# A change to a kernel

A Trainium2 kernel in Tile. Each change is traced through the code before it is run; then its result is given, and at the end why.

## The inputs

From the reference program:

~~~python
D_MODEL = 1024
BATCH = 1
SEQ = 256
DEPTH = 2
DEC_BATCH = 8
DEC_SEQ = 1
PAST_LEN = 2048
PAGE_SIZE = 128
D_MIX = D_MODEL
SSD_W = D_MIX // 2
SSD_HEAD_DIM = 64
SSD_H = SSD_W // SSD_HEAD_DIM
SSD_N = 64
SSD_G = 2
SSD_CONV_W = 4
SSD_CONV_DIM = SSD_W + 2 * SSD_G * SSD_N
CHUNK = 128
RWKV_W = D_MIX // 4
RWKV_N = 64
RWKV_H = RWKV_W // RWKV_N
W_LORA = 32
A_LORA = 32
G_LORA = 64
RWKV_FEAT = 3 * RWKV_W + W_LORA + A_LORA + G_LORA
RWKV_GN_EPS = RWKV_N * 1e-5
GLA_W = D_MIX - SSD_W - RWKV_W
GLA_H = 4
GLA_DV = GLA_W // GLA_H
GLA_DK = GLA_DV // 2
GK_LORA = 16
GATE_NORMALIZER = 16.0
IN_SIZES = (SSD_W, SSD_CONV_DIM, SSD_H, RWKV_FEAT, GLA_H * GLA_DK, GLA_H * GLA_DK, GLA_W, GK_LORA, GLA_W)
IN_DIM = SSD_W + SSD_CONV_DIM + SSD_H + RWKV_FEAT + 2 * GLA_H * GLA_DK + GLA_W + GK_LORA + GLA_W
F_DENSE = ((8 * D_MODEL // 3 + 127) // 128) * 128
N_EXPERTS = 8
TOP_K = 2
F_EXPERT = D_MODEL
N_DENSE = (DEPTH + 1) // 2
N_MOE = DEPTH // 2
LN_EPS = 1e-5
RMS_EPS = 1e-6
~~~

The reference program's inputs, by name, type and shape:

~~~text
x_prompt: float32 [1, 256, 1024]
x_sample: float32 [8, 1, 1024]
c_prompt: float32 [1, 1024]
c_sample: float32 [8, 1024]
state_ssd: float32 [2, 8, 8, 64, 64]
state_ssd_conv: float32 [2, 8, 3, 768]
state_rwkv: float32 [2, 8, 4, 64, 64]
state_rwkv_shift: float32 [2, 8, 896]
state_gla: float32 [2, 8, 4, 32, 64]
w_ada: float32 [2, 1024, 6144]
b_ada: float32 [2, 6144]
w_in: float32 [2, 1024, 2968]
w_out: float32 [2, 1024, 1024]
ssd_conv_w: float32 [2, 4, 768]
ssd_conv_b: float32 [2, 768]
ssd_dt_bias: float32 [2, 8]
ssd_a_log: float32 [2, 8]
ssd_d: float32 [2, 8]
ssd_norm_g: float32 [2, 512]
rwkv_mu: float32 [2, 896]
rwkv_w0: float32 [2, 256]
rwkv_w2: float32 [2, 32, 256]
rwkv_a0: float32 [2, 256]
rwkv_a2: float32 [2, 32, 256]
rwkv_g2: float32 [2, 64, 256]
rwkv_k_k: float32 [2, 256]
rwkv_k_a: float32 [2, 256]
rwkv_r_k: float32 [2, 4, 64]
rwkv_ln_g: float32 [2, 256]
rwkv_ln_b: float32 [2, 256]
gla_w_gk2: float32 [2, 16, 128]
gla_b_gk: float32 [2, 128]
gla_norm_g: float32 [2, 64]
ln_mix_g: float32 [2, 1024]
ln_mix_b: float32 [2, 1024]
ln_ffn_g: float32 [2, 1024]
ln_ffn_b: float32 [2, 1024]
ffn_w_gate: float32 [1, 1024, 2816]
ffn_w_up: float32 [1, 1024, 2816]
ffn_w_down: float32 [1, 2816, 1024]
moe_router: float32 [1, 1024, 8]
moe_w_gate: float32 [1, 8, 1024, 1024]
moe_w_up: float32 [1, 8, 1024, 1024]
moe_w_down: float32 [1, 8, 1024, 1024]
~~~

## The kernel

This version passes the check below. Parts that the changes do not touch are left out, as marked.

~~~python
import numpy as np
import concourse.bass as bass
import concourse.tile as tile
from concourse import mybir
F32 = mybir.dt.float32
F32R = mybir.dt.float32r
U32 = mybir.dt.uint32
AF = mybir.ActivationFunctionType
OP = mybir.AluOpType
AX = mybir.AxisListType
PSUM = bass.MemoryType.PSUM
L, D, T, NB = 2, 1024, 256, 8
TT = T + NB
ALPHA = (2.0 * L) ** 0.25
FD, NE, FE = 2816, 8, 1024
NFD = FD // 128
RW0 = 1288
IN_TILES = (
    [[(RW0 + 768, 128)], [(1280, 8), (None, 24), (2696, 16)]]
    + [[(RW0 + c, 128)] for c in (256, 384, 0, 128, 512, 640)]
    + [[(512 + c, 128)] for c in range(0, 768, 128)]
    + [[(2184 + c, 128)] for c in range(0, 512, 128)]
    + [[(c, 128)] for c in range(0, 512, 128)]
    + [[(2712 + c, 128)] for c in range(0, 256, 128)])
PCOLS = {}
_at = 0
for _n, _w in [("b_ada", 48), ("lnm_g", 8), ("lnm_b", 8), ("lnf_g", 8), ("lnf_b", 8),
               ("conv_w", 24), ("conv_b", 6), ("norm_g", 4), ("ssd_d", 4), ("mu", 7),
               ("w0", 2), ("a0", 2), ("kk", 2), ("ka", 2), ("rk", 2), ("rlg", 2), ("rlb", 2),
               ("bgk", 1), ("glag", 1), ("dtb", 1), ("alog", 1),
               ("lora", 256), ("gk2", 128)]:
    PCOLS[_n] = (_at, _w)
    _at += _w
NP_ = _at
LV = (64, 32, 16, 8, 4, 2, 1)
CCOLS = {}
_at = 0
for _n, _w in [("ident", 128), ("blk", 128), ("mrw", 256), ("lt", 7 * 128), ("lm1", 128),
               ("causal", 128), ("ids", 64),
               ("lsc", 2), ("scn", 256), ("iota", 128)]:
    CCOLS[_n] = (_at, _w)
    _at += _w
NC_ = _at
def _constants():
    c = np.zeros((128, NC_), np.float32)
    i = np.arange(128)
    p, f = i[:, None], i[None, :]
    def put(name, a):
        o, w = CCOLS[name]
        c[: a.shape[0], o:o + w] = a.reshape(a.shape[0], w)
    put("ident", (p == f).astype(np.float32))
    put("blk", (p // 64 == f // 64).astype(np.float32))
    same = p // 64 == f // 64
    put("mrw", np.stack([same & (p < f), same & (p <= f)], 1).astype(np.float32))
    lt = [(p // (2 * b) == f // (2 * b)) & (p // b % 2 == 0) & (f // b % 2 == 1) for b in LV]
    put("lt", np.stack(lt, 1).astype(np.float32))
    put("lm1", lt[-1].T.astype(np.float32))
    put("causal", (p <= f).astype(np.float32))
    put("ids", (p % 64 == np.arange(64)[None, :]).astype(np.float32))
    lsc = np.where(p < 32, 1.0, np.where(p < 64, 0.0, 0.5))
    put("iota", np.broadcast_to(f, (128, 128)).astype(np.float32))
    put("lsc", np.concatenate([lsc, lsc], 1).astype(np.float32))
    put("scn", np.broadcast_to((np.arange(256) % 64 != 0).astype(np.float32), (128, 256)))
    return c
def _ft(v):
    v = np.asarray(v)
    v = v.reshape(v.shape[:-1] + (v.shape[-1] // 128, 128))
    return np.moveaxis(v, -1, 0)
def _pack(i):
# ... lines 70 to 74 left out
    cc = np.concatenate([i["c_prompt"], i["c_sample"]], 0)
# ... lines 76 to 81 left out
        at = 0
        for src, n in parts:
# ... lines 84 to 92 left out
    par = np.zeros((L, 128, NP_), f)
    def put(name, a):
        o, n = PCOLS[name]
        par[:, :, o:o + n] = np.moveaxis(a, 0, 1).reshape(L, 128, n)
# ... lines 97 to 129 left out
OUTS = {
# ... lines 131 to 135 left out
def _unpack(r):
# ... lines 137 to 149 left out
    return tuple(np.ascontiguousarray(a) for a in (
        y[:T][None], y[T:][:, None], p_ssd, p_conv, p_rwkv, p_shift, p_gla,
        o_ssd, o_conv, o_rwkv, o_shift, o_gla))
T2 = {"r": "sg ai gate k r v cs E1 E2 sq kk b k2 ka o ab xt x akt rbt rkt az bk nav q1 ah al hth htl xg",
      "d": "hh hl cv qk gv zs yh yl ea ath atl hk", "a": "adae"}
T1 = {"r": "lm le rt vt st gt vb", "d": "raw xb fs sq", "t": "w ends ee geg ed sm da dx ys rs8 lgt mx mf mi t8 posr cslot"}
TP = {"a": "ada adat", "d": "pj op fg fd eg0 ed",
      "r": "lo kn gr pa pb z p1 p2 p3 pn pr ph pg pc po sr sro gm gv gb fu eg1 ht sc"}
N2 = {"r": 22, "d": 16, "s": 10, "a": 1}
N1 = {"r": 6, "d": 3, "s": 14, "t": 16}
NP = {"a": 1, "d": 2, "r": 3, "s": 2}
def tag(table, name):
    for t, names in table.items():
        if name in names.split():
            return t
    return "s"
class Net:
    def __init__(self, nc, tc, I, O, stack):
        self.nc, self.tc, self.I, self.O = nc, tc, I, O
        p = lambda name, bufs, **k: stack.enter_context(tc.tile_pool(name=name, bufs=bufs, **k))
        self.cp = p("const", 1)
# ... lines 171 to 174 left out
        self.bp = p("big", 1)
        self.p2 = {t: p("f2" + t, n) for t, n in N2.items()}
        self.p1 = {t: p("f1" + t, n) for t, n in N1.items()}
# ... lines 178 to 183 left out
    def act(self, out, in_, func=AF.Copy, bias=0.0, scale=1.0):
        need = {AF.Exp: "natural_log_exp_and_others", AF.Ln: "natural_log_exp_and_others",
                AF.Silu: "silu_and_others", AF.Tanh: "silu_and_others"}.get(func)
        if need is not None and need != self.setname:
            pre = self.nc.scalar.preload_act_table_set(need)
            for a in self.acts:
                self.order(pre, a)
            self.acts, self.setname, self.pre = [], need, pre
        r = self.nc.scalar.activation(out, in_, func, bias=bias, scale=scale)
        if need is not None:
            self.order(r, self.pre)
            self.acts.append(r)
        return r
    def order(self, late, early):
        e = early.ins if hasattr(early, "ins") else early
        q = late.ins if hasattr(late, "ins") else late
        self.tc.add_manual_dep(q, e.name, mybir.DependencyInfo(
            mybir.DependencyClass.NoSync, mybir.DependencyReason.DATA), reason="table")
    def tt(self, out, a, b, op, e=None):
        return (e or self.nc.vector).tensor_tensor(out, a, b, op=op)
    def mul(self, out, a, b, e=None):
        return self.tt(out, a, b, OP.mult, e)
    def add(self, out, a, b, e=None):
        return self.tt(out, a, b, OP.add, e)
    def sub(self, out, a, b, e=None):
        return self.tt(out, a, b, OP.subtract, e)
    def ts(self, out, a, s1, op0, s2=None, op1=None, e=None):
        k = {} if op1 is None else {"op1": op1}
        return (e or self.nc.vector).tensor_scalar(out, a, s1, s2, op0=op0, **k)
    def stt(self, out, a, s, op0, b, op1):
        return self.nc.vector.scalar_tensor_tensor(out, a, s, b, op0=op0, op1=op1)
    def mm(self, out, lhsT, rhs, start=True, stop=True):
        return self.nc.tensor.matmul(out, lhsT, rhs, start=start, stop=stop)
    def f2(self, name, shape=None, dt=F32):
        self.n += 1
        t = tag(T2, name)
        return self.p2[t].tile(shape or [128, 2, TT], dt, tag="f2" + t, name=f"{name}_{self.n}")
    def f1(self, name, shape=None, dt=F32):
        self.n += 1
        t = tag(T1, name)
        return self.p1[t].tile(shape or [128, TT], dt, tag="f1" + t, name=f"{name}_{self.n}")
    def ps(self, name, shape=None):
        self.n += 1
        t = tag(TP, name)
        return self.pp[t].tile(shape or [128, 512], F32, tag="ps" + t, name=f"{name}_{self.n}")
    def tr(self, out, in_):
        k = in_.shape[0]
        return self.nc.tensor.transpose(out, in_, self.ident[:k, :k])
    def P(self, l, name, sl=slice(None)):
        o, w = PCOLS[name]
        return self.par[:, l, o:o + w][:, sl]
    def C(self, name):
        o, w = CCOLS[name]
        return self.cst[:, o:o + w]
    def block(self, src, n=1024):
        self.n += 1
        w = self.wp.tile([128, 1024], F32, tag="w", name=f"w_{self.n}")
        self.nc.sync.dma_start(w[:, :n], src)
        hi = self.hp.tile([128, 1024], F32R, tag="h", name=f"wh_{self.n}")
        lo = self.lp.tile([128, 1024], F32R, tag="l", name=f"wl_{self.n}")
        self.act(hi[:, :n], w[:, :n])
        self.sub(lo[:, :n], w[:, :n], hi[:, :n].bitcast(F32))
        return hi[:, :n], lo[:, :n]
    def mm3(self, ps, wh, wl, xh, xl, start, stop):
        self.mm(ps, wh, xh, start, False)
        self.mm(ps, wh, xl, False, False)
        self.mm(ps, wl, xh, False, stop)
    def split(self, hi, lo, x):
        self.act(hi, x)
        self.sub(lo, x, hi.bitcast(F32))
    def setup(self):
        nc, cp, I = self.nc, self.cp, self.I
        cs = cp.tile([128, 8, 9], F32, name="c_in")
        nc.scalar.dma_start(cs, I["c"])
        self.par = cp.tile([128, L, NP_], F32, name="par")
        nc.scalar.dma_start(self.par, I["par"].rearrange("l p n -> p l n"))
        self.cst = cp.tile([128, NC_], F32, name="cst")
        nc.scalar.dma_start(self.cst, I["cst"])
        self.x = self.bp.tile([128, 8, TT], F32, name="x")
        nc.scalar.dma_start(self.x, I["x"])
        self.ident = self.C("ident")
        self.onem = cp.tile([128, 128], F32, name="onem")
        nc.gpsimd.memset(self.onem, 1.0 / D)
        self.ones = cp.tile([128, 128], F32, name="ones")
        nc.gpsimd.memset(self.ones, 1.0)
        self.eps = cp.tile([128, 4], F32, name="eps")
        for k, v in enumerate((1e-5 / ALPHA ** 2, 1e-6, 64e-5, 1e-12)):
            nc.gpsimd.memset(self.eps[:, k:k + 1], v)
        self.half = cp.tile([128, L, 4], F32, name="half")
        o = PCOLS["w0"][0]
        self.ts(self.half, self.par[:, :, o:o + 4], 0.5, OP.mult)
        self.omu = cp.tile([128, L, 7], F32, name="omu")
        o = PCOLS["mu"][0]
        self.ts(self.omu, self.par[:, :, o:o + 7], -1.0, OP.mult, 1.0, OP.add)
        self.A = cp.tile([8, L], F32, name="A")
        for l in range(L):
            self.act(self.A[:, l:l + 1], self.P(l, "alog")[:8], AF.Exp)
        self.ts(self.A, self.A, -1.0, OP.mult)
        self.bada = cp.tile([128, L, 48], F32, name="bada")
        for j in range(6):
            self.ts(self.bada[:, :, j * 8:j * 8 + 8], self.par[:, :, j * 8:j * 8 + 8],
                    0.0 if j % 3 == 0 else 1.0, OP.add)
        self.mod = cp.tile([128, L, 6, 8, 9], F32, name="mod")
        e = cp.tile([128, 8, 9], F32, name="ce")
        self.act(e, cs, AF.Exp, scale=-1.0)
        self.ts(e, e, 1.0, OP.add)
        nc.vector.reciprocal(e, e)
        self.sc = cp.tile([128, 8, 32], F32, name="sc")
        nc.gpsimd.memset(self.sc, 0.0)
        self.mul(self.sc[:, :, :9], cs, e)
    def ada(self, l, j):
        for n in range(2):
            ps = self.ps("ada")
            for kq in range(4):
                self.n += 1
                w = self.ap.tile([128, 1024], F32, tag="wa", name=f"wa_{self.n}")
                self.nc.sync.dma_start(w, self.I["wada"][l, (j * 2 + n) * 4 + kq])
                for kc in range(2):
                    k = kq * 2 + kc
                    q = slice(k % 4 * 32, k % 4 * 32 + 32)
                    self.mm(ps[q], self.sc[:, k], w[:, kc * 512:kc * 512 + 512], k < 4, k >= 4)
            ev = self.f2("adae", [128, 512])
            self.act(ev, ps)
            pt = self.ps("adat", [128, 4, 4, 32])
            for c in range(4):
                self.tr(pt[:, c].rearrange("p a b -> p (a b)"), ev[:, c * 128:c * 128 + 128])
            m = self.mod[:, l, j, n * 4:n * 4 + 4, :]
            self.nc.vector.tensor_reduce(m, pt[:, :, :, :9].rearrange("p c h b -> p c b h"), axis=AX.X, op=OP.add)
            b = self.bada[:, l, j * 8 + n * 4:j * 8 + n * 4 + 4]
            self.add(m, m, b[:, :, None].to_broadcast([128, 4, 9]))
            if j % 3 == 2:
                self.ts(m, m, 1.0 / ALPHA, OP.mult)
    def modulate(self, l, j, keep=False):
        hs = []
        sh, sc = self.mod[:, l, j], self.mod[:, l, j + 1]
        for k in range(0, 8, 2):
            h = self.f2("hk" if keep else "h")
            for q in range(2):
                self.act(h[:, q, :T], self.x[:, k + q, :T], AF.Identity,
                         scale=sc[:, k + q, 0:1], bias=sh[:, k + q, 0:1])
            self.mul(h[:, :, T:], self.x[:, k:k + 2, T:], sc[:, k:k + 2, 1:])
            self.add(h[:, :, T:], h[:, :, T:], sh[:, k:k + 2, 1:])
            if keep:
                hs.append(h)
            else:
                hs.append((self.f2("hh", dt=F32R), self.f2("hl", dt=F32R)))
                self.split(hs[-1][0], hs[-1][1], h)
        return hs
    def stats(self):
        return self.ps("mu"), self.ps("e2")
    def residual(self, l, j, d, ps, st, last=True):
        g = self.mod[:, l, j, d]
        x = self.x[:, d]
        t = self.f1("rs8", [128, NB])
        self.mul(t[:, :NB], ps[:, T:TT], g[:, 1:])
        self.stt(x[:, :T], ps[:, :T], g[:, 0:1], OP.mult, x[:, :T], OP.add)
        self.add(x[:, T:], x[:, T:], t[:, :NB])
        if last:
            self.stat(d, st)
    def stat(self, d, st):
        x = self.x[:, d]
        sq = self.f1("sq")
        self.act(sq, x, AF.Square)
        self.mm(st[0][:, :TT], self.onem, x, start=d == 0, stop=d == 7)
        self.mm(st[1][:, :TT], self.onem, sq, start=d == 0, stop=d == 7)
    def rsqrt(self, out, in_, eps, scale=1.0):
        self.act(out, in_, AF.Ln, bias=eps, scale=scale)
        self.act(out, out, AF.Exp, scale=-0.5)
    def norm(self, l, st, g, b, out=None):
        mu = self.f2("mu2")
# ... lines 354 to 357 left out
        for k in range(0, 8, 2):
# ... lines 359 to 365 left out
            if out is not None:
                self.nc.sync.dma_start(out[:, k:k + 2], x)
    def tile_mm(self, ps, hi, lo, hs, ks=range(8)):
        ks = list(ks)
        for i, k in enumerate(ks):
            fs = slice(k * 128, k * 128 + 128)
            xh, xl = hs[k // 2]
            self.mm3(ps, hi[:, fs], lo[:, fs], xh[:, k % 2], xl[:, k % 2], i == 0, i == len(ks) - 1)
    def out_proj(self, l, y):
        st = self.stats()
        for d in range(8):
            hi, lo = self.block(self.I["wout"][l, d])
            ps = self.ps("op")[:, :TT]
            self.tile_mm(ps, hi, lo, y, (4, 5, 6, 7, 0, 1, 2, 3))
            self.residual(l, 2, d, ps, st)
        self.norm(l, st, self.P(l, "lnm_g"), self.P(l, "lnm_b"))
    def ffn(self, l, h):
        a = []
        for f in range(NFD):
            pg, pu = self.ps("fg")[:, :TT], self.ps("fu")[:, :TT]
            for m, ps in ((0, pg), (1, pu)):
                hi, lo = self.block(self.I["ffgu"][f, m])
                self.tile_mm(ps, hi, lo, h)
            if f % 2 == 0:
                a.append((self.f2("ah", dt=F32R), self.f2("al", dt=F32R)))
            s = self.f1("fs")
            self.act(s, pg, AF.Silu)
            self.mul(s, s, pu)
            self.split(a[-1][0][:, f % 2], a[-1][1][:, f % 2], s)
        st = self.stats()
        for d in range(8):
            ps = self.ps("fd")[:, :TT]
            for k0, n in ((0, 8), (8, 8), (16, 6)):
                hi, lo = self.block(self.I["ffd"][d][:, k0 * 128:(k0 + n) * 128], n * 128)
                for k in range(n):
                    f, fs = k0 + k, slice(k * 128, k * 128 + 128)
                    xh, xl = a[f // 2]
                    self.mm3(ps, hi[:, fs], lo[:, fs], xh[:, f % 2], xl[:, f % 2], f == 0, f == NFD - 1)
            self.residual(l, 5, d, ps, st)
        self.norm(l, st, self.P(l, "lnf_g"), self.P(l, "lnf_b"))
    def proj(self, l, i, h):
        hi, lo = self.block(self.I["win"][l, i])
        ps = self.ps("pj")[:, :TT]
        self.tile_mm(ps, hi, lo, h)
        return ps
    def mixer(self, l, h):
        nc = self.nc
        s_shift = self.cp.tile([128, 7, NB], F32, tag="sshift", name=f"sshift_{l}")
        nc.gpsimd.dma_start(s_shift, self.I["s_shift"][l])
        sho = self.cp.tile([128, 7, 9], F32, tag="sho", name=f"sho_{l}")
        mu, omu = self.P(l, "mu"), self.omu[:, l]
        def shifted(i, j, m):
            ps = self.proj(l, i, h)
            raw = self.f1("raw", [128, 1 + TT])
            nc.gpsimd.memset(raw[:, 0:1], 0.0)
            self.act(raw[:, 1:], ps)
            self.act(m, ps, scale=omu[:, j:j + 1])
            self.stt(m[:, :T], raw[:, :T], mu[:, j:j + 1], OP.mult, m[:, :T], OP.add)
            self.stt(m[:, T:], s_shift[:, j], mu[:, j:j + 1], OP.mult, m[:, T:], OP.add)
            nc.gpsimd.tensor_copy(sho[:, j], raw[:, T:T + 9])
        lm, e = self.f1("lm"), self.f1("le")
# ... lines 427 to 429 left out
        self.act(e, lm, AF.Tanh, scale=self.C("lsc")[:, 0:1])
# ... lines 431 to 433 left out
        sg, ai, gate = self.f2("sg"), self.f2("ai"), self.f2("gate")
        for r0, r1, dst, o in ((0, 32, sg, 0), (32, 64, ai, 2), (64, 128, gate, None)):
            for q in range(2):
                ps = self.ps("lo")[:, :TT]
# ... lines 438 to 447 left out
        R = self.rwkv_prep(l, k, sg, ai)
# ... lines 449 to 453 left out
        S = self.ssd_prep(l, dg)
        G = self.gla_prep(l, dg)
        o = self.rwkv(l, R, r, v)
        xc = self.conv(l, h)
        qk, gv = self.f2("qk"), self.f2("gv")
        for q in range(2):
            self.act(qk[:, q], self.proj(l, 14 + q, h), scale=32 ** -0.5 if q == 0 else 1.0)
        for q in range(2):
            self.act(gv[:, q], self.proj(l, 16 + q, h))
        z = []
        for p_ in range(3):
            t = self.f2("zs")
            for q in range(2):
                self.act(t[:, q], self.proj(l, 18 + 2 * p_ + q, h), AF.Silu)
            z.append(t)
        y = self.ssd(l, S, xc)
        og = self.gla(l, G, qk, gv)
        self.rwkv_out(l, R, o, r, v, gate)
        self.gla_out(l, og, z[2])
        st = self.ps("ssq")[:, :TT]
        for p_ in range(2):
# ... lines 475 to 497 left out
        cs = self.f2("cs", S2)
# ... lines 499 to 506 left out
        self.act(ee, ends, AF.Exp, scale=-CW)
        self.act(E1, cs, AF.Exp, scale=-CW)
        self.act(E2, cs, AF.Exp, scale=CW)
        self.sub(s3, cs, s3)
        self.act(s3, s3, AF.Exp, scale=-CW)
        self.sub(c4, ends[:, :, None].to_broadcast([128, 8, 64]), c4)
        self.act(cs, cs, AF.Exp, scale=-CW)
# ... lines 514 to 516 left out
            ps = self.ps("kn")[:, :TT]
# ... lines 518 to 532 left out
    def rwkv(self, l, R, r, v):
        nc = self.nc
        blk, ident, ids = self.C("blk"), self.ident, self.C("ids")
# ... lines 536 to 539 left out
        lt = self.C("lt").rearrange("p (b f) -> p b f", b=7)
        mrw = self.C("mrw").rearrange("p (b f) -> p b f", b=2)
        S4 = [128, 4, 128]
        def bc(a):
            return a[:, None, :].to_broadcast(S4)
# ... lines 545 to 548 left out
            def gram(a, cs_, take):
                for hp in range(2):
                    ba = hp * 64
                    ps = self.ps("gr", [128, len(cs_), 2, 128])
                    for i, c in enumerate(cs_):
                        for hc in range(2):
                            self.mm(ps[:, i, hc], a[ba:ba + 64, hc, sl], c[ba:ba + 64, hc, sl])
                    take(slice(2 * hp, 2 * hp + 2), ps)
            def b2(a):
                return a[:, None, :].to_broadcast([128, 2, 128])
            ab, xt, x = self.f2("ab", S4), self.f2("xt", S4), self.f2("x", S4)
            akt, rbt, rkt = self.f2("akt", S4), self.f2("rbt", S4), self.f2("rkt", S4)
            def t_be(us, ps):
                self.mul(xt[:, us], ps[:, 0], b2(lt[:, 6]))
                self.mul(rbt[:, us], ps[:, 1], b2(mrw[:, 1]))
            def t_ka(us, ps):
                self.mul(akt[:, us], ps[:, 0], b2(mrw[:, 0]))
                self.mul(rkt[:, us], ps[:, 1], b2(mrw[:, 1]))
            gram(be, (al, rh), t_be)
            self.sub(xt, bc(ident), xt)
            def t_al(us, ps):
                self.act(ab[:, us], ps[:, 0])
                self.mul(x[:, us], ps[:, 0], b2(self.C("lm1")))
            gram(al, (be,), t_al)
            self.sub(x, bc(ident), x)
            pa = self.ps("pa", S4)
# ... lines 575 to 581 left out
            pb = self.ps("pb", S4)
# ... lines 583 to 592 left out
                p1 = self.ps("p1", S4)
# ... lines 594 to 597 left out
                p2 = self.ps("p2", S4)
# ... lines 599 to 601 left out
                    p3 = self.ps("p3", S4)
# ... lines 603 to 607 left out
            pn = self.ps("pn", S4)
# ... lines 609 to 611 left out
            pr = self.ps("pr", [128, 2, 128])
# ... lines 613 to 622 left out
                ph = self.ps("ph", [128, 2, 64])
                if not first:
                    pg = self.ps("pg", [128, 2, 64])
# ... lines 626 to 637 left out
                    pc = self.ps("pc", [128, 2, 64])
# ... lines 639 to 642 left out
            po = self.ps("po", [128, 2, 128])
# ... lines 644 to 654 left out
        def row(a, b0):
            return a.rearrange("p h b -> p b h")[:, b0:b0 + 4, :, None].to_broadcast([128, 4, 2, 64])
        ps_o = self.ps("sro", [128, 2, NB])
# ... lines 658 to 666 left out
            ps = self.ps("sr", SB)
# ... lines 668 to 677 left out
        return o
    def rwkv_out(self, l, R, o, r, v, gate):
        blk, k2 = self.C("blk"), R["k2"]
        rlg, rlb, rkp = self.P(l, "rlg"), self.P(l, "rlb"), self.P(l, "rk")
        t, rs = self.f2("gn"), self.f2("gr")
        for q in range(2):
            ps = self.ps("gm")[:, :TT]
            self.mm(ps, blk, o[:, q])
            self.stt(o[:, q], ps, -1.0 / 64, OP.mult, o[:, q], OP.add)
            self.act(t[:, q], o[:, q], AF.Square)
            p2 = self.ps("gv")[:, :TT]
            self.mm(p2, blk, t[:, q])
            self.rsqrt(rs[:, q], p2, self.eps[:, 2:3], scale=1.0 / 64)
            self.stt(t[:, q], r[:, q], rkp[:, q:q + 1], OP.mult, k2[:, q], OP.mult)
            p3 = self.ps("gb")[:, :TT]
            self.mm(p3, blk, t[:, q])
            self.mul(t[:, q], p3, v[:, q])
        self.mul(o, o, rs)
        for q in range(2):
            self.ts(o[:, q], o[:, q], rlg[:, q:q + 1], OP.mult, rlb[:, q:q + 1], OP.add)
        self.add(o, o, t)
        self.mul(o, o, gate)
    def gla_prep(self, l, dg):
        nc = self.nc
        bgk = self.P(l, "bgk")
        ps = self.ps("gk")[:, :TT]
# ... lines 704 to 707 left out
        self.act(t, t, AF.Exp, scale=-1.0)
# ... lines 709 to 711 left out
        one = self.ones
# ... lines 713 to 725 left out
        ke, ec = self.f1("gke", [128, 2, 128]), self.f1("gec", [128, 2, 128])
        self.sub(ke, cg[:, :, 127:128].to_broadcast([128, 2, 128]), cg)
        self.act(ke, ke, AF.Exp, scale=1.0 / 16)
        self.act(ec, cg, AF.Exp, scale=1.0 / 16)
        eg = self.f1("geg", [128, NB])
        self.act(eg, g[:, T:], AF.Exp, scale=1.0 / 16)
        return es, ke, ec, eg
    def gla(self, l, G, qk, gv):
        nc = self.nc
        es, ke, ec, eg = G
        lt = self.C("lt").rearrange("p (b f) -> p b f", b=7)
        sc = [self.f1("gsc", [128, 2, 128]) for _ in range(4)]
        for li in range(-1, 7):
            src = qk
            if li >= 0:
                src = self.f2("gqk", [128, 2, 256])
                self.mul(src, qk[:, :, :T], es[li][:, None, :].to_broadcast([128, 2, 256]))
            for hh in range(4):
                ps = self.ps("gg", [128, 2, 128])
                hr = slice(hh * 32, hh * 32 + 32)
                for c in range(2):
                    cc = slice(c * 128, c * 128 + 128)
                    self.mm(ps[:, c], src[hr, 1, cc], src[hr, 0, cc])
                S3 = [128, 2, 128]
                if li < 0:
                    self.mul(sc[hh], ps, self.ident[:, None, :].to_broadcast(S3))
                else:
                    nc.vector.copy_predicated(sc[hh], lt[:, li][:, None, :].bitcast(U32).to_broadcast(S3), ps)
        self.mul(ke, ke, qk[:, 1, :T].rearrange("p (c t) -> p c t", c=2))
        qe = self.f1("gqe", [128, 128])
        self.mul(qe, qk[:, 0, 128:T], ec[:, 1])
        vt = self.f2("gvt", [128, 2, 256])
        kt = self.f1("gkt", [128, 2, 128])
        pv, pk = self.ps("gpv", [128, 2, 256]), self.ps("gpk", [128, 2, 128])
        for c in range(2):
            for hc in range(2):
                self.tr(pv[:, c, hc * 128:hc * 128 + 128], gv[:, hc, c * 128:c * 128 + 128])
            self.tr(pk[:, c], ke[:, c])
        self.act(vt, pv)
        self.act(kt, pk)
        s1 = self.f1("gs1", [128, 64])
        for c in range(2):
            ps = self.ps("gst", [128, 4, 64])
            self.mm(ps.rearrange("p a b -> p (a b)"), kt[:, c], vt[:, c])
            for hh in range(4):
                hr = slice(hh * 32, hh * 32 + 32)
                if c == 0:
                    self.act(s1[hr], ps[hr, hh])
                else:
                    self.stt(sf[hr], s1[hr], ec[hr, 1, 127:128], OP.mult, ps[hr, hh], OP.add)
            if c == 0:
                sf = self.f1("gsf", [128, 64])
        nc.gpsimd.dma_start(self.O["p_gla"][l], sf)
        o = self.f2("og")
        for hc in range(2):
            po = self.ps("gpo", [128, 2, 128])
            for hh in (2 * hc, 2 * hc + 1):
                ba = hh % 2 * 64
                for c in range(2):
                    p = po[ba:ba + 64, c]
                    self.mm(p, vt[:, c, hh * 64:hh * 64 + 64], sc[hh][:, c], True, c == 0)
                    if c == 1:
                        self.mm(p, s1[hh * 32:hh * 32 + 32], qe[hh * 32:hh * 32 + 32], False, True)
            self.act(o[:, hc, :T].rearrange("p (c t) -> p c t", c=2), po)
        SB = [128, NB, 64]
        s, u = self.f2("sgl", SB), self.f2("sgu", SB)
        nc.gpsimd.dma_start(s, self.I["s_gla"][l])
        vb = self.rows([gv[:, q, T:] for q in range(2)], "gvb")
        for hh in range(4):
            self.bcast(u[hh * 32:hh * 32 + 32], vb, hh * 64, 32, [[256, NB], [1, 64]])
        self.mul(s, s, eg[:, :, None].to_broadcast(SB))
        self.mul(u, u, qk[:, 1, T:, None].to_broadcast(SB))
        self.add(s, s, u)
        nc.gpsimd.dma_start(self.O["o_gla"][l], s)
        for hc in range(2):
            ps = self.ps("gso", [128, NB])
            for bb in range(NB):
                for hh in (2 * hc, 2 * hc + 1):
                    ba, hr = hh % 2 * 64, slice(hh * 32, hh * 32 + 32)
                    self.mm(ps[ba:ba + 64, bb:bb + 1], s[hr, bb], qk[hr, 0, T + bb:T + bb + 1])
            self.act(o[:, hc, T:], ps)
        return o
    def gla_out(self, l, o, z):
        sq, rs = self.f2("gsq"), self.f2("grs")
        self.act(sq, o, AF.Square)
        for q in range(2):
            ps = self.ps("gn")[:, :TT]
            self.mm(ps, self.C("blk"), sq[:, q])
            self.rsqrt(rs[:, q], ps, self.eps[:, 1:2], scale=1.0 / 64)
        self.stt(o, o, self.P(l, "glag"), OP.mult, rs, OP.mult)
        self.mul(o, o, z)
    def rows(self, cols, name):
        n = len(cols)
        ps = self.ps(name, [128, n, 128])
        for i, a in enumerate(cols):
            self.tr(ps[:NB, i], a)
        t = self.f1(name, [128, n, 128])
        self.act(t[:NB], ps[:NB])
        self.n += 1
        d = self.dp.tile([NB, n, 128], F32, name=f"{name}_d{self.n}")
        self.nc.gpsimd.dma_start(d, t[:NB])
        return d
    def bcast(self, out, d, off, n, dims):
        src = d[:]
        src = bass.AP(tensor=src.tensor, offset=src.offset + off, ap=[[0, n]] + dims)
        self.nc.gpsimd.dma_start(out, src)
    def ssd_prep(self, l, dg):
        nc = self.nc
        h8 = slice(0, 8)
        R = self.f1("ssdr", [128, T + 2 * NB])
        dt, da = self.f1("dt")[h8], self.f1("dta")[h8]
        ta = self.f1("ta")
        tk = self.f1("tk")
        nc.gpsimd.memset(tk, 0.0)
        cum = R[h8, :T]
        self.ts(da, dg[h8], self.P(l, "dtb")[h8], OP.add)
        self.act(ta[h8], da, AF.Abs)
        self.act(ta[h8], ta[h8], AF.Exp, scale=-1.0)
        self.act(ta[h8], ta[h8], AF.Ln, bias=1.0)
        self.stt(dt, da, 0.0, OP.max, ta[h8], OP.add)
        self.ts(da, dt, self.A[:, l:l + 1], OP.mult)
        for c in range(2):
            s_ = slice(c * 128, c * 128 + 128)
            nc.vector.tensor_tensor_scan(cum[:, s_], self.ones[h8], da[:, s_], 0.0, op0=OP.mult, op1=OP.add)
        nc.gpsimd.tensor_copy(R[h8, T:T + NB], dt[:, T:])
        nc.gpsimd.tensor_copy(R[h8, T + NB:], da[:, T:])
        DW = T + 2 * NB
        d = self.dp.tile([8, DW], F32, name=f"ssdd_{l}")
        nc.gpsimd.dma_start(d, R[h8])
        c2 = cum.rearrange("p (c t) -> p c t", c=2)
        self.sub(ta[h8, :T].rearrange("p (c t) -> p c t", c=2), c2[:, :, 127:128].to_broadcast([8, 2, 128]), c2)
        self.act(ta[h8, :T], ta[h8, :T], AF.Exp)
        nc.vector.tensor_copy(tk[h8, :T], dt[:, :T])
        nc.vector.tensor_copy(tk[32:40, :T], cum)
# ... lines 860 to 865 left out
        S4 = [128, 4, 128]
        sc, ce, ed = [], self.f2("ce", S4), self.f1("ed", [128, 4, 1])
# ... lines 868 to 879 left out
        sm = self.f1("sm", [128, 4, 2, NB])
# ... lines 881 to 885 left out
    def conv(self, l, h):
        nc = self.nc
        cw, cb = self.P(l, "conv_w").rearrange("p (t k) -> p t k", k=4), self.P(l, "conv_b")
        scv = self.cp.tile([128, 6, 3, NB], F32, tag="scv", name=f"scv_{l}")
        nc.sync.dma_start(scv, self.I["s_conv"][l])
        cvo = self.cp.tile([128, 6, 27], F32, tag="cvo", name=f"cvo_{l}")
        nc.gpsimd.tensor_copy(cvo[:, :, 3:19], scv[:, :, 1:].rearrange("p t k b -> p t (k b)"))
        xc = []
# ... lines 894 to 913 left out
    def ssd(self, l, S, xc):
        nc = self.nc
        sc, ce, ed, tt_, sm, da = S
        bcv = xc[2]
        B, Cc = bcv[:, 0], bcv[:, 1]
        S4 = [128, 4, 128]
        yo = [self.f2("sy"), self.f2("sy")]
        s1 = None
        self.mul(ce, ce, Cc[:, None, 128:T].to_broadcast(S4))
        for c in range(2):
# ... lines 924 to 943 left out
                py = self.ps("py", [128, 2, 128])
# ... lines 945 to 959 left out
            if c == 0:
                s1 = self.f1("s1", [128, 4, 64])
                self.act(s1, pst)
            else:
                s2 = self.f1("s2", [128, 4, 64])
                self.mul(s2, s1, ed.to_broadcast([128, 4, 64]))
                self.add(s2, s2, pst)
                nc.gpsimd.dma_start(self.O["p_ssd"][l], s2)
        dx = self.f1("dx", [128, 4, NB])
        for p_ in range(2):
            self.mul(dx[:, 2 * p_:2 * p_ + 2], sm[:, 2 * p_:2 * p_ + 2, 0], xc[p_][:, :, T:])
        ys = self.f1("ys", [128, NB, 4])
        bd = self.rows([B[:, T:], Cc[:, T:]], "bcr")
        SB = [128, 2, 4, 64]
        bx = None
        for i in range(4):
            bs = slice(2 * i, 2 * i + 2)
            if i % 2 == 0:
                bx = [self.f2("bx", [128, 4, 2, 64]) for _ in range(2)]
# ... lines 979 to 983 left out
            def row(a):
                return a.rearrange("p h b -> p b h")[:, bs, :, None].to_broadcast(SB)
# ... lines 986 to 991 left out
            for g in range(2):
                hs = slice(2 * g, 2 * g + 2)
                self.mul(t[:, :, hs], bx[1][:, br, g:g + 1].to_broadcast([128, 2, 2, 64]), s[:, :, hs])
            nc.vector.tensor_reduce(ys[:, bs], t, axis=AX.X, op=OP.add)
        for p_ in range(2):
            for q in range(2):
                t = 2 * p_ + q
                self.stt(yo[p_][:, q, T:], xc[p_][:, q, T:], self.P(l, "ssd_d")[:, t:t + 1], OP.mult,
                         ys[:, :, t], OP.add)
        return yo
    def run(self):
        self.setup()
        self.ada(0, 0)
        self.ada(0, 1)
        for l in range(L):
            h = self.modulate(l, 0)
            y = self.mixer(l, h)
            for j in range(2, 6):
                self.ada(l, j)
            if l == 0:
                self.ada(1, 0)
                self.ada(1, 1)
            self.out_proj(l, y)
            if l == 0:
                self.ffn(l, self.modulate(l, 3))
            else:
                self.moe(l, self.modulate(l, 3, keep=True))
    def moe(self, l, h):
        nc = self.nc
        toks = ((0, 128), (128, 128), (256, 8))
        rt = self.cp.tile([128, 8, NE], F32, name="router")
        nc.sync.dma_start(rt, self.I["router"])
        lg = self.f1("lgt", [128, 3, NE])
        nc.gpsimd.memset(lg, 0.0)
# ... lines 1026 to 1044 left out
        mask, comb, pos = (self.cp.tile(S8, F32, name=n) for n in ("mask", "comb", "pos"))
# ... lines 1046 to 1054 left out
        before = self.f1("before", [128, 128])
# ... lines 1056 to 1064 left out
                ps = self.ps("ht", [128, 4, 128])
# ... lines 1066 to 1071 left out
        ps = self.ps("cnt", [128, NE])
        for t, (t0, n) in enumerate(toks):
            self.mm(ps, self.ones[:n], mask[:n, t], t == 0, t == 2)
        cnt = self.cp.tile([128, 1], F32, name="cnt")
        nc.vector.tensor_reduce(cnt, ps, axis=AX.X, op=OP.max)
        cnti = self.cp.tile([128, 1], mybir.dt.int32, name="cnti")
# ... lines 1078 to 1089 left out
    def finish(self, l, st):
        self.norm(l, st, self.P(l, "lnf_g"), self.P(l, "lnf_b"), out=self.O["y"])
    def experts(self, l, r, last):
        nc, io = self.nc, self.C("iota")
        toks, mask, comb, pos, hth, htl = self.routed
# ... lines 1095 to 1100 left out
        for pr in range(4):
# ... lines 1102 to 1108 left out
            pc = self.ps("cs", [128, 2])
# ... lines 1110 to 1164 left out
                ps = self.ps("sc")[:, :TT]
# ... lines 1166 to 1169 left out
        return st
    def expert_mm(self, ps, lhs, ws):
        for k in range(8):
            xh, xl = lhs(k)
            hi, lo = ws[k // 2]
            w = slice(k % 2 * 512, k % 2 * 512 + 512)
            self.mm(ps, xh, hi[:, w], k == 0, False)
            self.mm(ps, xh, lo[:, w], False, False)
            self.mm(ps, xl, hi[:, w], False, k == 7)
def build(nc, tc, I, O):
    from contextlib import ExitStack
    with ExitStack() as stack:
        n = Net(nc, tc, I, O, stack)
        n.run()
INS = ("c", "par", "cst", "x", "wada", "win", "wout", "ffgu", "ffd", "moe", "router",
       "s_shift", "s_conv", "s_ssd", "s_rwkv", "s_gla")
def kernel(**inputs):
    import concourse.bacc as bacc
    from concourse.bass_utils import run_bass_kernel_spmd
    packed = _pack({k: np.asarray(v) for k, v in inputs.items()})
    nc = bacc.Bacc("TRN2", target_bir_lowering=False, num_devices=1)
    I = {k: nc.dram_tensor("in_" + k, packed[k].shape, F32, kind="ExternalInput").ap() for k in INS}
    O = {k: nc.dram_tensor("out_" + k, s, F32, kind="ExternalOutput").ap() for k, s in OUTS.items()}
    with tile.TileContext(nc) as tc:
        build(nc, tc, I, O)
    r = run_bass_kernel_spmd(nc, [{"in_" + k: packed[k] for k in INS}], core_ids=[0])
    return _unpack({k: r.results[0]["out_" + k] for k in OUTS})
~~~

## The check

Each version is built for the chip and then run in the instruction-level simulator with its race detector on. The run must end, and the outputs must be finite and agree with the reference within bounds. A version can fail by a data race, a semaphore race, a deadlock, NaN or inf, wrong values, a read of memory that it has not written, or a refusal by the build. The simulator fills memory that was never written with NaN and refuses most reads of bytes that still belong to an earlier tile. Tile gives a tile its slot at its first write; tiles of one tag take their slots in the order in which the code first writes them, while other ready work may be reordered; a deadlock over slots is found when the kernel is built.

## Change 1, to the kernel above

~~~diff
--- before.py
+++ after.py
@@ -36,7 +36,7 @@
 CCOLS = {}
 _at = 0
 for _n, _w in [("ident", 128), ("blk", 128), ("mrw", 256), ("lt", 7 * 128), ("lm1", 128),
-               ("causal", 128), ("ids", 64),
+               ("causal", 128), ("ids", 64), ("ltd", 192),
                ("lsc", 2), ("scn", 256), ("iota", 128)]:
     CCOLS[_n] = (_at, _w)
     _at += _w
@@ -54,6 +54,10 @@
     put("mrw", np.stack([same & (p < f), same & (p <= f)], 1).astype(np.float32))
     lt = [(p // (2 * b) == f // (2 * b)) & (p // b % 2 == 0) & (f // b % 2 == 1) for b in LV]
     put("lt", np.stack(lt, 1).astype(np.float32))
+    q = np.arange(32)[None, :]
+    p32 = p % 32
+    ltd = [(p32 // (2 * b) == q // (2 * b)) & (p32 // b % 2 == 0) & (q // b % 2 == 1) for b in LV[2:]] + [p32 == q]
+    put("ltd", np.stack(ltd, 1).astype(np.float32))
     put("lm1", lt[-1].T.astype(np.float32))
     put("causal", (p <= f).astype(np.float32))
     put("ids", (p % 64 == np.arange(64)[None, :]).astype(np.float32))
@@ -154,7 +158,7 @@
       "d": "hh hl cv qk gv zs yh yl ea ath atl hk", "a": "adae"}
 T1 = {"r": "lm le rt vt st gt vb", "d": "raw xb fs sq", "t": "w ends ee geg ed sm da dx ys rs8 lgt mx mf mi t8 posr cslot"}
 TP = {"a": "ada adat", "d": "pj op fg fd eg0 ed",
-      "r": "lo kn gr pa pb z p1 p2 p3 pn pr ph pg pc po sr sro gm gv gb fu eg1 ht sc"}
+      "r": "lo kn gr pa pb z p1 p2 p3 pn pr ph pg pc po sr sro gm gv gb gg1 fu eg1 ht sc"}
 N2 = {"r": 22, "d": 16, "s": 10, "a": 1}
 N1 = {"r": 6, "d": 3, "s": 14, "t": 16}
 NP = {"a": 1, "d": 2, "r": 3, "s": 2}
@@ -231,10 +235,10 @@
         return self.nc.tensor.transpose(out, in_, self.ident[:k, :k])
     def P(self, l, name, sl=slice(None)):
         o, w = PCOLS[name]
-        return self.par[:, l, o:o + w][:, sl]
+        return self.par[:, l, o - 48:o - 48 + w][:, sl]
     def C(self, name):
         o, w = CCOLS[name]
-        return self.cst[:, o:o + w]
+        return self.cst[:, o - 128:o - 128 + w]
     def block(self, src, n=1024):
         self.n += 1
         w = self.wp.tile([128, 1024], F32, tag="w", name=f"w_{self.n}")
@@ -255,13 +259,10 @@
         nc, cp, I = self.nc, self.cp, self.I
         cs = cp.tile([128, 8, 9], F32, name="c_in")
         nc.scalar.dma_start(cs, I["c"])
-        self.par = cp.tile([128, L, NP_], F32, name="par")
-        nc.scalar.dma_start(self.par, I["par"].rearrange("l p n -> p l n"))
-        self.cst = cp.tile([128, NC_], F32, name="cst")
-        nc.scalar.dma_start(self.cst, I["cst"])
-        self.x = self.bp.tile([128, 8, TT], F32, name="x")
-        nc.scalar.dma_start(self.x, I["x"])
-        self.ident = self.C("ident")
+        self.bada = cp.tile([128, L, 48], F32, name="bada")
+        nc.scalar.dma_start(self.bada, I["par"][:, :, :48].rearrange("l p n -> p l n"))
+        self.ident = cp.tile([128, 128], F32, name="ident")
+        nc.scalar.dma_start(self.ident, I["cst"][:, :128])
         self.onem = cp.tile([128, 128], F32, name="onem")
         nc.gpsimd.memset(self.onem, 1.0 / D)
         self.ones = cp.tile([128, 128], F32, name="ones")
@@ -269,39 +270,47 @@
         self.eps = cp.tile([128, 4], F32, name="eps")
         for k, v in enumerate((1e-5 / ALPHA ** 2, 1e-6, 64e-5, 1e-12)):
             nc.gpsimd.memset(self.eps[:, k:k + 1], v)
+        for j in (1, 2, 4, 5):
+            b = self.bada[:, :, j * 8:j * 8 + 8]
+            self.ts(b, b, 1.0, OP.add)
+        self.mod = cp.tile([128, L, 6, 8, 9], F32, name="mod")
+        self.sc = cp.tile([128, 8, 32], F32, name="sc")
+        nc.gpsimd.memset(self.sc, 0.0)
+        self.act(self.sc[:, :, :9], cs, AF.Silu)
+    def setup2(self):
+        nc, cp, I = self.nc, self.cp, self.I
+        self.x = self.bp.tile([128, 8, TT], F32, name="x")
+        nc.sync.dma_start(self.x, I["x"])
+        self.par = cp.tile([128, L, NP_ - 48], F32, name="par")
+        nc.scalar.dma_start(self.par, I["par"][:, :, 48:].rearrange("l p n -> p l n"))
+        self.cst = cp.tile([128, NC_ - 128], F32, name="cst")
+        nc.scalar.dma_start(self.cst, I["cst"][:, 128:])
+        self.ltd = self.C("ltd").rearrange("p (b f) -> p b f", b=6)
         self.half = cp.tile([128, L, 4], F32, name="half")
-        o = PCOLS["w0"][0]
+        o = PCOLS["w0"][0] - 48
         self.ts(self.half, self.par[:, :, o:o + 4], 0.5, OP.mult)
         self.omu = cp.tile([128, L, 7], F32, name="omu")
-        o = PCOLS["mu"][0]
+        o = PCOLS["mu"][0] - 48
         self.ts(self.omu, self.par[:, :, o:o + 7], -1.0, OP.mult, 1.0, OP.add)
         self.A = cp.tile([8, L], F32, name="A")
-        for l in range(L):
-            self.act(self.A[:, l:l + 1], self.P(l, "alog")[:8], AF.Exp)
-        self.ts(self.A, self.A, -1.0, OP.mult)
-        self.bada = cp.tile([128, L, 48], F32, name="bada")
-        for j in range(6):
-            self.ts(self.bada[:, :, j * 8:j * 8 + 8], self.par[:, :, j * 8:j * 8 + 8],
-                    0.0 if j % 3 == 0 else 1.0, OP.add)
-        self.mod = cp.tile([128, L, 6, 8, 9], F32, name="mod")
-        e = cp.tile([128, 8, 9], F32, name="ce")
-        self.act(e, cs, AF.Exp, scale=-1.0)
-        self.ts(e, e, 1.0, OP.add)
-        nc.vector.reciprocal(e, e)
-        self.sc = cp.tile([128, 8, 32], F32, name="sc")
-        nc.gpsimd.memset(self.sc, 0.0)
-        self.mul(self.sc[:, :, :9], cs, e)
-    def ada(self, l, j):
-        for n in range(2):
+    def ada(self, l, j, n, first=False):
+        if True:
             ps = self.ps("ada")
             for kq in range(4):
                 self.n += 1
-                w = self.ap.tile([128, 1024], F32, tag="wa", name=f"wa_{self.n}")
-                self.nc.sync.dma_start(w, self.I["wada"][l, (j * 2 + n) * 4 + kq])
+                src = self.I["wada"][l, (j * 2 + n) * 4 + kq]
+                if first:
+                    ws = [self.f2("k", [128, 512]) for _ in range(2)]
+                    for kc in range(2):
+                        self.nc.sync.dma_start(ws[kc], src[:, kc * 512:kc * 512 + 512])
+                else:
+                    w = self.ap.tile([128, 1024], F32, tag="wa", name=f"wa_{self.n}")
+                    self.nc.sync.dma_start(w, src)
+                    ws = [w[:, :512], w[:, 512:]]
                 for kc in range(2):
                     k = kq * 2 + kc
                     q = slice(k % 4 * 32, k % 4 * 32 + 32)
-                    self.mm(ps[q], self.sc[:, k], w[:, kc * 512:kc * 512 + 512], k < 4, k >= 4)
+                    self.mm(ps[q], self.sc[:, k], ws[kc], k < 4, k >= 4)
             ev = self.f2("adae", [128, 512])
             self.act(ev, ps)
             pt = self.ps("adat", [128, 4, 4, 32])
@@ -313,6 +322,10 @@
             self.add(m, m, b[:, :, None].to_broadcast([128, 4, 9]))
             if j % 3 == 2:
                 self.ts(m, m, 1.0 / ALPHA, OP.mult)
+    def fill(self, n=1):
+        for _ in range(n):
+            if self.todo:
+                self.ada(*self.todo.pop(0))
     def modulate(self, l, j, keep=False):
         hs = []
         sh, sc = self.mod[:, l, j], self.mod[:, l, j + 1]
@@ -407,6 +420,8 @@
         hi, lo = self.block(self.I["win"][l, i])
         ps = self.ps("pj")[:, :TT]
         self.tile_mm(ps, hi, lo, h)
+        if i >= 8:
+            self.fill()
         return ps
     def mixer(self, l, h):
         nc = self.nc
@@ -466,9 +481,11 @@
             for q in range(2):
                 self.act(t[:, q], self.proj(l, 18 + 2 * p_ + q, h), AF.Silu)
             z.append(t)
+        self.rwkv_out(l, R, o, r, v, gate)
         y = self.ssd(l, S, xc)
         og = self.gla(l, G, qk, gv)
-        self.rwkv_out(l, R, o, r, v, gate)
+        self.ssd_step(l, S, xc, y)
+        self.gla_step(l, G, qk, gv, og)
         self.gla_out(l, og, z[2])
         st = self.ps("ssq")[:, :TT]
         for p_ in range(2):
@@ -734,23 +751,41 @@
         nc = self.nc
         es, ke, ec, eg = G
         lt = self.C("lt").rearrange("p (b f) -> p b f", b=7)
-        sc = [self.f1("gsc", [128, 2, 128]) for _ in range(4)]
-        for li in range(-1, 7):
+        sc = [self.f2("gsc", [128, 2, 2, 128]) for _ in range(2)]
+        d = self.f1("gd", [128, 4, 2, 32])
+        for p in range(2):
+            nc.gpsimd.memset(sc[p], 0.0)
+        S3 = [128, 2, 32]
+        def block_scores(src, hh, blocks, n):
+            ps = self.ps(f"gg{hh % 2}", [128, 2, n])
+            hr = slice(hh * 32, hh * 32 + 32)
+            for c in range(2):
+                for j, i in blocks:
+                    self.mm(ps[j:j + n, c], src[hr, 1, c * 128 + j:c * 128 + j + n],
+                            src[hr, 0, c * 128 + i:c * 128 + i + n])
+            return ps
+        for li in (2, 3, 4, 5, 6, -1, 0, 1):
             src = qk
             if li >= 0:
                 src = self.f2("gqk", [128, 2, 256])
                 self.mul(src, qk[:, :, :T], es[li][:, None, :].to_broadcast([128, 2, 256]))
+            n = LV[li] if li in (0, 1) else 32
             for hh in range(4):
-                ps = self.ps("gg", [128, 2, 128])
-                hr = slice(hh * 32, hh * 32 + 32)
-                for c in range(2):
-                    cc = slice(c * 128, c * 128 + 128)
-                    self.mm(ps[:, c], src[hr, 1, cc], src[hr, 0, cc])
-                S3 = [128, 2, 128]
-                if li < 0:
-                    self.mul(sc[hh], ps, self.ident[:, None, :].to_broadcast(S3))
+                if li in (0, 1):
+                    ps = block_scores(src, hh, [(j, j + n) for j in range(0, 128, 2 * n)], n)
+                    for j in range(0, 128, 2 * n):
+                        self.act(sc[hh // 2][j:j + n, hh % 2, :, j + n:j + 2 * n], ps[j:j + n])
+                    continue
+                ps = block_scores(src, hh, [(j, j) for j in range(0, 128, 32)], 32)
+                m = self.ltd[:, li - 2 if li >= 0 else 5, None, :]
+                if li == 2:
+                    self.mul(d[:, hh], ps, m.to_broadcast(S3))
                 else:
-                    nc.vector.copy_predicated(sc[hh], lt[:, li][:, None, :].bitcast(U32).to_broadcast(S3), ps)
+                    nc.vector.copy_predicated(d[:, hh], m.bitcast(U32).to_broadcast(S3), ps)
+            if li == -1:
+                for p in range(2):
+                    for j in range(0, 128, 32):
+                        self.act(sc[p][j:j + 32, :, :, j:j + 32], d[j:j + 32, 2 * p:2 * p + 2])
         self.mul(ke, ke, qk[:, 1, :T].rearrange("p (c t) -> p c t", c=2))
         qe = self.f1("gqe", [128, 128])
         self.mul(qe, qk[:, 0, 128:T], ec[:, 1])
@@ -783,10 +818,14 @@
                 ba = hh % 2 * 64
                 for c in range(2):
                     p = po[ba:ba + 64, c]
-                    self.mm(p, vt[:, c, hh * 64:hh * 64 + 64], sc[hh][:, c], True, c == 0)
+                    self.mm(p, vt[:, c, hh * 64:hh * 64 + 64], sc[hh // 2][:, hh % 2, c], True, c == 0)
                     if c == 1:
                         self.mm(p, s1[hh * 32:hh * 32 + 32], qe[hh * 32:hh * 32 + 32], False, True)
             self.act(o[:, hc, :T].rearrange("p (c t) -> p c t", c=2), po)
+        return o
+    def gla_step(self, l, G, qk, gv, o):
+        nc = self.nc
+        eg = G[3]
         SB = [128, NB, 64]
         s, u = self.f2("sgl", SB), self.f2("sgu", SB)
         nc.gpsimd.dma_start(s, self.I["s_gla"][l])
@@ -804,7 +843,6 @@
                     ba, hr = hh % 2 * 64, slice(hh * 32, hh * 32 + 32)
                     self.mm(ps[ba:ba + 64, bb:bb + 1], s[hr, bb], qk[hr, 0, T + bb:T + bb + 1])
             self.act(o[:, hc, T:], ps)
-        return o
     def gla_out(self, l, o, z):
         sq, rs = self.f2("gsq"), self.f2("grs")
         self.act(sq, o, AF.Square)
@@ -843,7 +881,8 @@
         self.act(ta[h8], ta[h8], AF.Exp, scale=-1.0)
         self.act(ta[h8], ta[h8], AF.Ln, bias=1.0)
         self.stt(dt, da, 0.0, OP.max, ta[h8], OP.add)
-        self.ts(da, dt, self.A[:, l:l + 1], OP.mult)
+        self.act(self.A[:, l:l + 1], self.P(l, "alog")[h8], AF.Exp)
+        self.ts(da, dt, self.A[:, l:l + 1], OP.mult, -1.0, OP.mult)
         for c in range(2):
             s_ = slice(c * 128, c * 128 + 128)
             nc.vector.tensor_tensor_scan(cum[:, s_], self.ones[h8], da[:, s_], 0.0, op0=OP.mult, op1=OP.add)
@@ -965,6 +1004,11 @@
                 self.mul(s2, s1, ed.to_broadcast([128, 4, 64]))
                 self.add(s2, s2, pst)
                 nc.gpsimd.dma_start(self.O["p_ssd"][l], s2)
+        return yo
+    def ssd_step(self, l, S, xc, yo):
+        nc = self.nc
+        sm, da = S[4:]
+        B, Cc = xc[2][:, 0], xc[2][:, 1]
         dx = self.f1("dx", [128, 4, NB])
         for p_ in range(2):
             self.mul(dx[:, 2 * p_:2 * p_ + 2], sm[:, 2 * p_:2 * p_ + 2, 0], xc[p_][:, :, T:])
@@ -998,19 +1042,18 @@
                 t = 2 * p_ + q
                 self.stt(yo[p_][:, q, T:], xc[p_][:, q, T:], self.P(l, "ssd_d")[:, t:t + 1], OP.mult,
                          ys[:, :, t], OP.add)
-        return yo
     def run(self):
         self.setup()
-        self.ada(0, 0)
-        self.ada(0, 1)
+        for n in range(4):
+            self.ada(0, n // 2, n % 2, True)
+        self.setup2()
         for l in range(L):
+            self.todo = [(l, j, n) for j in range(2, 6) for n in range(2)]
+            if l == 0:
+                self.todo += [(1, j, n) for j in range(2) for n in range(2)]
             h = self.modulate(l, 0)
             y = self.mixer(l, h)
-            for j in range(2, 6):
-                self.ada(l, j)
-            if l == 0:
-                self.ada(1, 0)
-                self.ada(1, 1)
+            self.fill(99)
             self.out_proj(l, y)
             if l == 0:
                 self.ffn(l, self.modulate(l, 3))
~~~

### Trace

1. Hunks in order.
- `CCOLS`, `_constants`: new constant `ltd`, 6 masks × 32 = 192 columns.
- `TP`: `gg1` joins PSUM tag "r" (3 slots); `gg0` falls to "s" (2 slots).
- `P`, `C`: offsets shifted by 48 and 128.
- `setup`/`setup2`: `bada` and `ident` loaded alone; `sc` through Silu; `x`, `par`, `cst` loaded later; `A` allocated only.
- `ada`: one half per call; with `first`, weights go into `f2("k", [128,512])` tiles, tag "r".
- `fill`, `proj`: one `ada` traced after each projection with i ≥ 8; PSUM "a" and "d".
- `mixer`: `rwkv_out` before `ssd`; `ssd_step` and `gla_step` after `gla`.
- `gla`: scores in blocks; `sc` becomes two f2 "s" tiles, `d` an f1 "s" tile.
- `ssd_prep`: `A` computed per layer, sign folded into `da`.
- `ssd`/`ssd_step` split; `run` builds `todo`.

2. Offsets. `b_ada` is columns 0..47 of `par`, `ident` columns 0..127 of `cst`. `C("blk")` gives 128−128 = 0; `P("lnm_g")` gives 48−48 = 0. `half` and `omu` subtract 48 by hand. Printed uses of the identity go through `self.ident`. `ltd` sits before `lsc`, and all printed lookups go by name. The left-out parts of `mixer`, `gla_prep`, `ssd_prep` and `moe` cannot be checked for raw indexing of `par` or `cst`.

3. Setup values. `bada` had +1 for j%3 ≠ 0, that is j = 1, 2, 4, 5; the new loop lists these four. `cs/(1+exp(-cs))` equals Silu(cs). Columns 9..31 of `sc` are zeroed by the memset before the activation. `da = dt * exp(alog) * -1` equals the old product. `A[:, l]` is written on the line before its read. Does `ada(…, first=True)` read anything from `setup2`? It reads `sc`, `bada`, `mod` and `ident`, all set in `setup`, and the input `wada`.

4. First `ada`. Calls n = 0..3 give (j, n) = (0,0), (0,1), (1,0), (1,1). Each makes 8 tiles of 512×4 = 2048 bytes, below the [128,2,264] tile of 2112 bytes. 32 tiles pass through 22 slots; each is read by one matmul that needs only `sc` and the single "a" bank, which earlier calls free. Flags: k = 0..3 start in quadrants 0..3, k = 4..7 add in the same quadrants. The Trainium skill, "PSUM — Partial Sum Buffer", states that groups in different quadrants of one bank are independent.

5. `todo`. Layer 0 holds 8 + 4 = 12 items; projections i = 8..23 give 16 calls of `fill`, so all 12 are traced in the mixer, and `fill(99)` drains any rest. `mod[:, l, 2]` is first read in `out_proj`, `mod[:, 1, 0..1]` in layer 1's `modulate`: writers come first. Can `fill` block on a slot? `ada` uses PSUM "a", `adae` and `wa`, none shared with the projection's "pj" tile. `adat` needs the one "a" slot after `act(ev, ps)` has read `ps`, and that read depends on nothing later.

6. Masks. For b ≤ 16, pairs with `p // (2b) == f // (2b)` lie inside one 32-block, so `ltd[0..4]` is the diagonal block of `lt[2..6]`; index 5 is the identity. li = 2 writes all of `d[:, hh]` by `mul` (finite × 0 = 0); li = 3..6 and −1 overwrite disjoint masked entries. After li = −1, `sc[p][j:j+32, :, :, j:j+32]` takes `d[j:j+32, 2p:2p+2]`, shape [32,2,2,32] on both sides; head hh lands at `sc[hh//2][:, hh%2]`, as the later matmul reads it.

7. Levels 0 and 1. li = 0: n = 64, block (0,64): key rows 0..63, query columns 64..127, which is `lt[0]`. li = 1: n = 32, blocks (0,32) and (64,96), which is `lt[1]`. The copies read `ps[j:j+n]` only for written j: partitions 0..63, then 0..31 and 64..95. The lower triangle comes from the memset of 0. The old roles are kept: `src[hr,1]` keys on partitions, `src[hr,0]` queries on columns.

8. PSUM in `block_scores`. Every matmul has start and stop. c = 1 clears the written-bits of c = 0's quadrant but not its data, and nothing accumulates afterwards. All writes into one `ps` use one row tile `hr`; different heads get different tiles, hence different banks while live. Operands: both inputs start at 32·hh, outputs at 0, 32, 64, 96. The Trainium skill, "TensorE: Matmul & The Clock Gate", allows row and column tile positions at those four values, including the 4×4 packing with K = M = 32. K = 32, M = 64 at partition 0 has the shape of the `po` matmul with `s1`. `mul` and `copy_predicated` take one PSUM input, and their SBUF operands start at partition 0.

9. PSUM slots. `gg0` is live only until its reader on VectorE or ScalarE; printed "s" tiles before it (`py`, `gk`) are read before `gla`. `rwkv_out` has finished its `gm`, `gv`, `gb` reads earlier in program order, so `gg1` finds "r" slots that free without waiting on `gla`.

10. f2 "s", 10 slots. Does moving `sc` there and delaying the steps close a cycle? Printed tiles live during `gla`: `o` of `rwkv` is tag "r"; `yo` 2, `sc` 2, `gqk` 1 at a time, `gvt` 1, `og` 1. `ce` is last read in `ssd`; `gn`, `gr` die in `rwkv_out`. That is at most 7, with `gqk` dead before `gvt`, 6. In `ssd_step`: `yo` 2, `og` 1, `bx` 2 and its temporaries; `sc` and `vt` are dead once `o[:, hc, :T]` is written. In `gla_step`: `yo` 2, `og`, `sgl`, `sgu` = 5. The allocation of `es` (up to 7 tiles) and of SSD's `sc` is left out; their tags are not visible, so the full count cannot be formed. f1 "s" loses four `gsc` tiles and gains one `gd`.

11. Moved reads. `ssd_step` takes `sm, da = S[4:]` and `B, Cc` from `xc[2]`, matching `ssd`'s unpacking; printed lines use `xc`, `ys`, `bx`, `SB`, all defined there. Lines 979–983 and 986–991 are left out. `eg = G[3]` matches `es, ke, ec, eg`. `og[:, :, T:]` is written in `gla_step` before `gla_out` reads it, and `yo[..., T:]` in `ssd_step` before `ssq`. `xc`, `qk`, `gv`, `zs`, `h` were already all live together in tag "d": 8 + 3 + 2 + 3 = 16, and `h` dies before `ssd`.

12. Space. `cst` plus `ident` grows by 768 bytes per partition; `par` shrinks by 384 and `ce` (288) goes. `sc` tiles are 2048 bytes, `d` is 1024, both under their slot sizes.

13. Weighing. No printed line yields a fault. The riskiest new access is `act(sc[…][j:j+n, …], ps[j:j+n])` on a partly written PSUM tile, closed by the shared `range(0, 128, 2 * n)` in writer and reader. The open risk is slot pressure in f2 "s" from unseen tiles. The version should pass.

Verdict before the run: it passes the check (chance of passing: 72 in 100).

### Result

The version passed the check.

## Why change 1 passed

A near version failed with a data race:

~~~text
PsumBankConflict: PSUM bank conflict (core 0): PE WRITE(gg_442_2399) and the earlier PE WRITE(gg_442_2399) both use PSUM bank 7, partitions 0-31, and nothing orders them: the earlier instruction is PE instruction #1132 and engine PE is only synchronized with PE instructions through #1125. PSUM collision: two Tensor Engine matmuls from different row tiles (stationary operands at SBUF partitions 0 and 64, tiling mode 32x32) write the same PSUM bank quadrant (partitions 0-31 and 0-31) without ordering. The PE array runs different row tiles of one tiling mode concurrently; on trn2 this is NRT error 1004 (PSUM_COLLISION) at 4 or more fp32 columns per matmul and silently wrong sums at 1-2 columns. [cut]
~~~

From that version to this one (the hunks that bear on the fault; 2 others are left out):

~~~diff
--- before.py
+++ after.py
@@ -753,20 +753,16 @@
         lt = self.C("lt").rearrange("p (b f) -> p b f", b=7)
         sc = [self.f2("gsc", [128, 2, 2, 128]) for _ in range(2)]
-        d = [self.f1("gd", [128, 2, 2, 32]) for _ in range(2)]
+        d = self.f1("gd", [128, 4, 2, 32])
         for p in range(2):
             nc.gpsimd.memset(sc[p], 0.0)
-        S4 = [128, 2, 2, 32]
-        def block_scores(src, blocks, n):
-            ps = [self.ps("gg", [128, 2, 2, n]) for _ in range(2)]
-            for hh in range(4):
-                hr = slice(hh * 32, hh * 32 + 32)
-                for c in range(2):
-                    for j, i in blocks:
-                        self.mm(ps[hh % 2][j:j + n, hh // 2, c], src[hr, 1, c * 128 + j:c * 128 + j + n],
-                                src[hr, 0, c * 128 + i:c * 128 + i + n])
+        S3 = [128, 2, 32]
+        def block_scores(src, hh, blocks, n):
+            ps = self.ps(f"gg{hh % 2}", [128, 2, n])
+            hr = slice(hh * 32, hh * 32 + 32)
+            for c in range(2):
+                for j, i in blocks:
+                    self.mm(ps[j:j + n, c], src[hr, 1, c * 128 + j:c * 128 + j + n],
+                            src[hr, 0, c * 128 + i:c * 128 + i + n])
             return ps
-        def mask(m):
-            return m.to_broadcast(S4)
-        lm = self.ltd
         for li in (2, 3, 4, 5, 6, -1, 0, 1):
             src = qk
@@ -774,22 +770,21 @@
                 src = self.f2("gqk", [128, 2, 256])
                 self.mul(src, qk[:, :, :T], es[li][:, None, :].to_broadcast([128, 2, 256]))
-            if li in (0, 1):
-                n = LV[li]
-                ps = block_scores(src, [(j, j + n) for j in range(0, 128, 2 * n)], n)
-                for p in range(2):
+            n = LV[li] if li in (0, 1) else 32
+            for hh in range(4):
+                if li in (0, 1):
+                    ps = block_scores(src, hh, [(j, j + n) for j in range(0, 128, 2 * n)], n)
                     for j in range(0, 128, 2 * n):
-                        self.act(sc[p][j:j + n, :, :, j + n:j + 2 * n], ps[p][j:j + n])
-                continue
-            ps = block_scores(src, [(j, j) for j in range(0, 128, 32)], 32)
-            m = lm[:, li - 2 if li >= 0 else 5, None, None, :]
-            for p in range(2):
+                        self.act(sc[hh // 2][j:j + n, hh % 2, :, j + n:j + 2 * n], ps[j:j + n])
+                    continue
+                ps = block_scores(src, hh, [(j, j) for j in range(0, 128, 32)], 32)
+                m = self.ltd[:, li - 2 if li >= 0 else 5, None, :]
                 if li == 2:
-                    self.mul(d[p], ps[p], mask(m))
+                    self.mul(d[:, hh], ps, m.to_broadcast(S3))
                 else:
-                    nc.vector.copy_predicated(d[p], mask(m.bitcast(U32)), ps[p])
+                    nc.vector.copy_predicated(d[:, hh], m.bitcast(U32).to_broadcast(S3), ps)
             if li == -1:
                 for p in range(2):
                     for j in range(0, 128, 32):
-                        self.act(sc[p][j:j + 32, :, :, j:j + 32], d[p][j:j + 32])
+                        self.act(sc[p][j:j + 32, :, :, j:j + 32], d[j:j + 32, 2 * p:2 * p + 2])
         self.mul(ke, ke, qk[:, 1, :T].rearrange("p (c t) -> p c t", c=2))
         qe = self.f1("gqe", [128, 128])
~~~

The change could most easily have broken in the PSUM target of the block scores. Each head's matmuls take their stationary operand from `src[hr, 1, …]` with `hr = slice(hh * 32, hh * 32 + 32)`, so each head is a different row tile, and every head writes a block at output partition 0.

The Trainium skill, "PSUM — Partial Sum Buffer", states that different row tiles may not access one bank at once. It also reports that two such writes into one bank × quadrant raise error 1004 at 4 or more fp32 columns. The message agrees, and these blocks have 32 columns.

The near version allocated `ps = [self.ps("gg", [128, 2, 2, n]) for _ in range(2)]` and wrote `ps[hh % 2][j:j + n, hh // 2, c]`. Heads 0 and 2 thus shared one tile. The message names stationary operands at partitions 0 and 64, which are these heads, writing partitions 0-31 (j = 0) of `gg_442_2399` in bank 7, likely at li = 2. Their columns are disjoint, but the rule goes by bank and quadrant.

Here `ps = self.ps(f"gg{hh % 2}", [128, 2, n])` is allocated per call, and `block_scores(src, hh, …)` is called per head, so each tile sees one `hr`. A bank passes to another head only after its tile's readers finish. On the chip: not run.

The trace in hindsight. The forecast was right. Step 8 decided it: "All writes into one `ps` use one row tile `hr`", though it did not cite the row-tile rule, and step 13 ranked another access as riskiest.

Step 7 is false in part: "The lower triangle comes from the memset of 0". In the four diagonal 32×32 blocks the copy from `d` overwrites `sc`, and those zeros come from the masked `mul` at li = 2.

Several steps rested on left-out lines: step 5 (six of the 16 `fill` calls), step 10 (the tag of `o`, the `es` tiles) and step 11 (three `cv` tiles). The pass settles the doubts on f2 "s" slots and on raw `par`/`cst` indexing.

To carry over. When small-K matmuls are packed into shared PSUM tiles, list for each tile the start partitions of the stationary operands that write it. Two row tiles of one tiling mode writing the same bank and quadrant with nothing to order them collide even on disjoint columns, so give each row tile its own PSUM tile.
